# A change to a kernel

A Trainium2 kernel in raw Bass. Each change is traced through the code before it is run; then its result is given, and at the end why.

## The inputs

From the reference program:

~~~python
D_MODEL = 2048
BATCH = 1
SEQ = 256
DEPTH = 1
CHUNK = 64
Q_BLOCK = 2 * CHUNK
MIX_WIDTH = D_MODEL
ATTN_WIDTH = MIX_WIDTH // 2
ATTN_HEADS = 8
ATTN_HEAD_DIM = ATTN_WIDTH // ATTN_HEADS
LRU_WIDTH = MIX_WIDTH - ATTN_WIDTH
LRU_BLOCKS = 8
LRU_BLOCK_DIM = LRU_WIDTH // LRU_BLOCKS
CONV_WIDTH = 4
LRU_C = 8.0
OFF_Q = 0
OFF_K = OFF_Q + ATTN_WIDTH
OFF_V = OFF_K + ATTN_WIDTH
OFF_F = OFF_V + ATTN_WIDTH
OFF_LX = OFF_F + ATTN_HEADS
OFF_LY = OFF_LX + LRU_WIDTH
IN_COLS = OFF_LY + LRU_WIDTH
PEER_HEADS = 8
PEER_N_KEYS = 128
PEER_N_EXPERTS = PEER_N_KEYS * PEER_N_KEYS
PEER_QUERY_DIM = 256
PEER_HALF = PEER_QUERY_DIM // 2
PEER_TOPK = 16
PEER_TOKEN_BLOCK = 128
N_ADA = 6
EPS = 1e-6
DEPTH_2 = 2
N_A = DEPTH_2 // 2
N_B = DEPTH_2 - N_A
SSM_WIDTH = D_MODEL
SSM_GROUP = 16
SSM_GROUPS = SSM_WIDTH // SSM_GROUP
SSM_STATE = 64
N_HEADS = 16
N_KV = 4
HPG = N_HEADS // N_KV
HEAD_DIM = D_MODEL // N_HEADS
ATT_WIDTH = N_HEADS * HEAD_DIM
N_BRANCH = 3
CMP_LEN = 32
CMP_STRIDE = 16
def setup_inputs(seed=0):
    out = dict(first_inputs(seed))
    for name, value in second_inputs(seed + 1).items():
        if name != "x":
            out[name + "_2"] = value
    return out
def setup_inputs(seed=0):
    import zlib
    import numpy as np
    out = dict(_drawn_inputs(seed))
    spreads = {}
    factors = {'conv_b': 3.9,
     'lru_b_a': 8.0,
     'lru_b_x': 8.0,
     'g_attn_out': 2.811,
     'norm_g_2': 8.0,
     'mod_b_2': 8.0,
     'ssm_lam_re_2': 8.0,
     'ssm_b_re_2': 2.834,
     'ssm_b_im_2': 2.784,
     'ssm_c_re_2': 2.868,
     'ssm_c_im_2': 2.815,
     'ssm_b_glu_2': 8.0,
     'kv_norm_g_2': 8.0,
     'kv_mod_b_2': 8.0,
     'cmp_pe_2': 23.472,
     'cmp_b1_2': 39.889,
     'cmp_b2_2': 64.0,
     'final_norm_g_2': 8.179}
    for name, (base, spread) in spreads.items():
        noise = np.random.default_rng([zlib.crc32(name.encode()), seed]).standard_normal(out[name].shape)
        drawn = base * np.exp(spread * noise) if base else spread * noise
        out[name] = __import__('jax').numpy.asarray(drawn.astype(out[name].dtype))
    for name, factor in factors.items():
        out[name] = (out[name] * factor).astype(out[name].dtype)
    return out
~~~

## The kernel

This version passes the check below. Parts that the changes do not touch are left out, as marked.

~~~python
import concourse.bass as bass
from concourse import mybir
from contextlib import ExitStack
import numpy as np
F32 = mybir.dt.float32
F32R = mybir.dt.float32r
BF16 = mybir.dt.bfloat16
U32 = mybir.dt.uint32
I32 = mybir.dt.int32
ALU = mybir.AluOpType
ACT = mybir.ActivationFunctionType
AX = mybir.AxisListType.X
P = 128
T = 256
D = 2048
KT = D // P
# ... lines 17 to 61 left out
    before = list(BANK_USES)[:list(BANK_USES).index(stage)]
    return 1 + sum(BANK_USES[b][m % 4 // 2] for b in before) + m // 4 + 1
def use_of(stage, i, pos):
    return CHUNK0[stage] // R + (STAGES[stage][0] // R) * i + pos // R
VEC = [("b_ada", 96), ("b_mod2", 128), ("g_mix", 16), ("g_ffn", 16),
       ("g_final", 16), ("g_merge", 16), ("g_l0", 16), ("g_l1", 16), ("g_kv", 16), ("g_final2", 16),
       ("conv_w", 32), ("conv_b", 8), ("lru_b_a", 8), ("lru_b_x", 8), ("lru_lambda", 8), ("ssm_d", 16),
       ("b_glu", 16), ("cmp_b1", 2), ("cmp_b2", 2), ("cmp_pe", 64), ("lam_re", 64), ("lam_im", 64), ("c_col", 16)]
VOFF = {}
for _name, _n in VEC:
    VOFF[_name] = sum(n for m, n in VEC if m in VOFF)
NVEC = sum(n for _, n in VEC)
def build(nc, a):
    ctx = ExitStack()
    with ctx:
        def sb(name, shape, dt=F32):
            return ctx.enter_context(nc.sbuf_tensor(name, shape, dt))
        def sem(name):
# ... lines 80 to 90 stand in the diff
        hots = ExitStack()
        with hots:
            hotA = hots.enter_context(nc.sbuf_tensor("hotA", [P, 4, 8, P], F32))
            hotB = hots.enter_context(nc.sbuf_tensor("hotB", [P, 4, 8, P], F32))
        experts = ExitStack()
        with experts:
            Ghi = experts.enter_context(nc.sbuf_tensor("Ghi", [P, 8, T], F32R))
            Glo = experts.enter_context(nc.sbuf_tensor("Glo", [P, 8, T], F32R))
            vhi = experts.enter_context(nc.sbuf_tensor("vhi", [P, 2, 2, 512], F32R))
            vlo = experts.enter_context(nc.sbuf_tensor("vlo", [P, 2, 2, 512], F32R))
            y = experts.enter_context(nc.sbuf_tensor("y", [P, 2, D], F32))
        Hhi = sb("Hhi", [P, KT, T], F32R)
        Hlo = sb("Hlo", [P, KT, T], F32R)
        whi = sb("whi", [P, 2, 8, P], F32R)
        wlo = sb("wlo", [P, 2, 8, P], F32R)
        early_g = y[:, 0, 0:4 * T].rearrange("p (a b) -> p a b", a=4)
        vec = sb("vec", [P, NVEC])
        mod_ab = sb("mod_ab", [P, 2, 224])
        mod = mod_ab[:, 0]
        sums = sb("sums", [P, R, 2])
        head_sums = sb("head_sums", [P, 2, 3])
        gain = sb("gain", [P, 5, KT])
        cond = sb("cond", [P, D])
        cst = sb("cst", [P, 2])
        ident = sb("ident", [P, P])
        ones = sb("ones", [P, T])
        iota_t = sb("iota_t", [P, T])
        cmp_neg = sb("cmp_neg", [P, 2, NCMP])
        cmp_one = sb("cmp_one", [P, 2, NCMP])
        in16 = sb("in16", [P, 8])
        par16 = sb("par16", [P, 2])
        in64 = sb("in64", [P, 2])
        neg64 = sb("neg64", [P, 2])
        ident16 = sb("ident16", [P, P], BF16)
        causal16 = sb("causal16", [P, P], BF16)
        iota16b = sb("iota16b", [P, P], BF16)
# ... lines 127 to 141 stand in the diff
        WB = ctx.enter_context(nc.psum_tensor("work_b", [P, 512], F32))
        WC = ctx.enter_context(nc.psum_tensor("work_c", [P, 512], F32))
        WD = ctx.enter_context(nc.psum_tensor("work_d", [P, 512], F32))
        def V(name, n=None):
            o = VOFF[name]
            return vec[:, o:o + (n or dict(VEC)[name])]
        class Region:
            def __init__(self, at=0):
                self.at = at
            def __call__(self, *shape, parts=P, dt=None):
                n = int(np.prod(shape))
                v = arena[0:parts, self.at:self.at + n]
                self.at += n
                assert self.at <= NA, self.at
                if dt is not None:
                    v = v.bitcast(dt)
                if len(shape) == 1:
                    return v
                names = "abcdef"[:len(shape)]
                return v.rearrange(f"p ({' '.join(names)}) -> p {' '.join(names)}",
                                   **{k: s for k, s in zip(names[1:], shape[1:])})
        r = Region()
# ... lines 164 to 169 left out
        PT = r(3, P)
        xc, rg, ig, ut, at_, t1, t2, gx = [r(T) for _ in range(8)]
        gate_w = r(2, P)
        w_f = Region(18568)(KT, 8)
        rowmax, rowsum, rowrec = r(2), r(2), r(2)
        sp8, lam_t = r(2, 8), r(3, 8)
        fl = r(6, T, parts=8)
        cm = r(2, T, parts=8)
        SQ = Region(14472)(KT, T)
        itmp = Region(14472)(T, dt=I32)
        SQ2 = Region()(KT, T)
        rstd1 = hotA[:, 0, 0:2, :].rearrange("p a b -> p (a b)")
        b_f = sb("b_f", [8, 1])
        r = Region()
        cols = r(2, T)
        weight = var[:, 0]
        peer_sums = sd[:, 0, 0:16].rearrange("p (a b) -> p a b", a=2)
# ... lines 187 to 197 stand in the diff
        Qp = r(2, T)
        S4 = r(4, P)
        v1f, v2f = r(TOPK), r(TOPK)
        i1u, i2u = r(TOPK, dt=U32), r(TOPK, dt=U32)
        i1f, i2f = r(TOPK), r(TOPK)
        cand = r(TOPK, TOPK)
        vs = r(TOPK)
        ic, ich, icl = r(TOPK, dt=U32), r(TOPK, dt=U32), r(TOPK, dt=U32)
        chf, clf = r(TOPK), r(TOPK)
        hot1, hot2 = r(TOPK, TOPK), r(TOPK, TOPK)
        picked = r(3, 2, HEADS, TOPK)
        pmax, psum_, prec = r(2, HEADS), r(2, HEADS), r(2, HEADS)
        r = Region()
        Y = r(KT, T)
        SZ = r(KT, T)
        BB = r(2, KT, 64)
        theta = r(PAIRS + 4)
        mag = r(PAIRS)
        disc = arena[:, 2 * KT * T:r.at]
        CC = r(2, PAIRS, 16)
        ssm_at = r.at
# ... lines 219 to 228 left out
        r = Region()
# ... lines 230 to 233 left out
        disc_in = arena[:, 0:r.at]
        pe_ = [r(PAIRS) for _ in range(3)]
        e = [r(KT, 64) for _ in range(3)]
        assert r.at <= 2 * KT * T
        r = Region(ssm_at - 2 * PAIRS * 16)
        e += [r(KT, 64) for _ in range(4)]
        assert r.at <= 14472
        r = Region()
# ... lines 242 to 247 left out
        nsa_at = r.at
        W1 = [r(CMP_L, P), H[:].rearrange("p a b -> p (a b)").rearrange("p (a b) -> p a b", b=P)]
# ... lines 250 to 252 left out
        r = Region(nsa_at)
# ... lines 254 to 261 left out
        SZn = H[:, 0:6, :].rearrange("p (a b) c -> p a b c", a=2)
# ... lines 263 to 266 left out
        bank_free = [sem(f"bank{i}_free") for i in range(4)]
# ... lines 268 to 270 left out
        vec_loaded = [sem(f"vec{i}_loaded") for i in range(2)]
        vec_free = [sem(f"vec{i}_free") for i in range(2)]
        prep_loaded = [sem(f"prep{i}_loaded") for i in range(2)]
        early_stored = [sem(f"early{i}_stored") for i in range(4)]
        stage_end = sem("stage_end")
        params = sem("params_loaded")
        vec_in = sem("vec_in")
        x_loaded = sem("x_loaded")
        S = {}
        def s(name):
            if name not in S:
                S[name] = sem(name)
            return S[name]
        for name in ("consts_ready cond_ready prod_ready biased merged_scaled "
                     "disc_e disc_saved c_col_ready scale_in_psum scale_row scale_col lam_ready cond_loaded disc_loaded w1b_used "
                     "squares_ready scaled_squares sums_ready var_ready sd_ready scaled_ready f_in_psum f_ready "
                     "log1p_ready gatew_loaded qk_ready vt_ready cm_ready scores_ready negmax_ready "
# ... lines 288 to 294 stand in the diff
                     "sn_in_psum negmax2 exps2 probs2 ptn_in_psum ptn_ready on_in_psum sz_ready combined "
                     "out_ready stored").split():
            s(name)
        block = ctx.enter_context(nc.Block())
        def meet(eng, state):
            eng.drain().then_inc(stage_end, 1)
            state[0] += 4
            eng.wait_ge(stage_end, state[0])
        GRANTED = dict(pe=('gates_in_psum', 's_in_psum', 'on_in_psum'), act=('attn_ready', 'pt_ready', 'lru_u_ready'),
                       dve=('lru_done', 's_ready', 'g_ready', 'combined'))
        NORMS = dict(mix=0, merged=1, ffn=2, final=3, l0=4, l1=5, final2=6)
        def loaded(eng, stage, i, pos):
            eng.wait_ge(slot_loaded[pos % R], 16 * (use_of(stage, i, pos) + 1))
        LATE = dict(ssm_out=0, kv=16, nsa=40, w_o=104)
        def half_of(stage, c, half):
            return 2 * (LATE[stage] + c) + half
        def late_product(eng, stage, c):
            eng.wait_ge(s("half_done"), half_of(stage, c, 1) + 3)
# ... lines 313 to 318 left out
        def _(sp):
# ... lines 320 to 323 left out
            def plain(stage, src, at=0):
                body, n = STAGES[stage][0:2]
                with sp.Fori(0, n) as i:
                    for pos in range(body):
                        load(stage, i, pos, src[at + body * i + pos])
# ... lines 329 to 366 left out
            sp.wait_ge(s("g_ready"), 33)
# ... lines 368 to 391 left out
            for j in range(4):
                sp.wait_ge(s("out_ready"), 4 * j + 4)
                sp.dma_start(a["out"][:, 4 * j:4 * j + 4, :], SQ[:, 4 * j:4 * j + 4, :]).then_inc(s("stored"), 16)
            sp.wait_ge(s("stored"), 64)
        @block.tensor
        def _(pe):
            mm = nc.tensor.matmul
            met = [0]
            uses = [0, 0, 0, 0]
            def gemm(stage, i, pos, out, bank, need=None, rhs=H, halves=(0, 1)):
                if need is not None:
                    pe.wait_ge(bank_free[bank], need + 1)
                if 0 in halves:
                    loaded(pe, stage, i, pos)
                for half in halves:
                    for k in range(8 * half, 8 * half + 8):
                        last = mm(out, ring[:, pos % R, k, :], rhs[:, k, :], start=(k == 0), stop=(k == KT - 1))
# ... lines 409 to 432 stand in the diff
                for half in halves:
                    n = half_of(stage, c, half)
                    pe.wait_ge(s("whi_ready"), n + 1)
                    for k in range(8):
                        kk = 8 * half + k
                        if rows is not None:
                            pe.wait_ge(s("h_ready"), rows + kk + 1)
                        mm(out, whi[:, half, k, :], Hhi[:, kk, :], start=(kk == 0), stop=False)
                        mm(out, whi[:, half, k, :], Hlo[:, kk, :], start=False, stop=False)
                    pe.wait_ge(s("wlo_ready"), n + 1)
                    for k in range(8):
                        kk = 8 * half + k
                        last = mm(out, wlo[:, half, k, :], Hhi[:, kk, :], start=False, stop=(kk == KT - 1))
                        if half == 1 and k == 0:
                            last.then_inc(slot_free[pos % R], 1)
                    last.then_inc(s("half_done"), 1)
            def gemm_rows(stage, i, g, db, hf, before, part=0):
                pos = AT[stage, "peer_v", 8 * g + 2 * db + hf] if stage == "early" else 8 + 2 * db + hf
                pair = banks[2 * (db % 2):2 * (db % 2) + 2]
                if hf == 0:
                    for th in range(2):
                        b = 2 * (db % 2) + th
                        pe.wait_ge(bank_free[b], uses[b] + before + db // 2 + 1)
                for half in range(2):
                    q = (16 * g if stage == "early" else 80 + 32 * i) + 4 * db + 2 * hf + half
                    pe.wait_ge(s("vhi_ready"), q + 1)
                    for th in range(2):
                        tok = slice(P * th, P * th + P)
                        for k in range(2):
                            n = 4 * hf + 2 * half + k
                            if db == 0 and th == 0:
                                pe.wait_ge(s("g_ready"), 8 * g + n + 2)
                            mm(pair[th][:], G_hi[part][:, n, tok], vhi[:, half, k, :], start=(n == 0), stop=False)
                            mm(pair[th][:], G_lo[part][:, n, tok], vhi[:, half, k, :], start=False, stop=False)
                    pe.wait_ge(s("vlo_ready"), q + 1)
# ... lines 468 to 474 left out
                    last.then_inc(s("v_used"), 1)
# ... lines 476 to 498 left out
            def plain(stage, rhs=H):
# ... lines 500 to 523 left out
            for b in range(4):
                pe.wait_ge(s("scale_row"), b + 1)
                for j in range(4 * b, 4 * b + 4):
                    last = mm(WB[:, j:j + 1], scale_row[:, j, :], ones[0:1, 0:1], start=True, stop=True)
# ... lines 528 to 530 left out
            for k in range(KT):
                last = mm(WB[0:8, 0:T], w_f[:, k, :], H[:, k, :], start=(k == 0), stop=(k == KT - 1))
# ... lines 533 to 620 left out
            def spread_tokens(u):
                h = u % 4
                pe.wait_ge(s("hot_ready"), u + 1)
                for m in (2 * u, 2 * u + 1):
                    pe.wait_ge(s("spread_copied"), m + 1)
                    bank = (WA, WB, WC)[m % 3]
                    for j in range(4):
                        last = mm(bank[:, P * j:P * j + P], hotA[:, h, 4 * (m % 2) + j, :], hotB[:, h, 4 * (m % 2) + j, :],
                                  start=True, stop=True)
                    last.then_inc(s("hot_used"), 1)
# ... lines 631 to 642 left out
            pe.wait_ge(s("flo_ready"), 4)
# ... lines 644 to 651 left out
            pe.wait_ge(s("y_done"), 1)
            for k in range(KT):
                pe.wait_ge(bank_free[k % 4], uses[k % 4] + k // 4 + 1)
                for th in range(2):
                    last = nc.tensor.transpose(banks[k % 4][:, P * th:P * th + P], y[:, th, P * k:P * k + P], ident[:])
                last.then_inc(s("y_turned"), 1)
# ... lines 658 to 724 left out
            pe.sem_inc(s("half_done"), 2)
            for g in range(16):
                gemm_split("ssm_out", 0, 3 * (g // 2) + g % 2, g, banks[g % 4][:, 0:T], g % 4, uses[g % 4] + g // 4,
                           rows=0 if g == 0 else None)
# ... lines 729 to 732 left out
            for c in range(24):
                gemm_split("kv", c // 8, c % 8, c, banks[c % 4][:, 0:T], c % 4, uses[c % 4] + c // 4,
                           rows=KT if c == 0 else None)
# ... lines 736 to 767 left out
            for k in range(KT):
                pe.wait_ge(s("h_ready"), 2 * KT + k + 1)
# ... lines 770 to 827 left out
            for c in range(16):
                gemm_split("w_o", c // 8, c % 8, c, banks[c % 4][:, 0:T], c % 4, uses[c % 4] + c // 4,
                           rows=3 * KT if c == 0 else None)
# ... lines 831 to 835 left out
        def _(act):
            A = nc.scalar.activation
            met = [0]
            def vec_sum(i, pos, n, col, half):
                act.wait_ge(s("prod_ready"), 2 * (8 * i + n) + half + 1)
                w = ring[:, pos % R, 8 * half:8 * half + 8, :].rearrange("p k n -> p (k n)")
                A(w, w, ACT.Copy, accum_out=mod_ab[:, half, bass.ds(col, 1)])
                if half == 1:
                    act.drain().then_inc(slot_free[pos % R], 1)
            def high(stage, i, pos, c, halves=(0, 1)):
                if 0 in halves:
                    loaded(act, stage, i, pos)
                for half in halves:
                    act.wait_ge(s("half_done"), half_of(stage, c, half) + 1)
                    A(whi[:, half], ring[:, pos % R, 8 * half:8 * half + 8, :], ACT.Copy).then_inc(s("whi_ready"), 1)
            def norm_high(call, bias):
                for k in range(KT):
                    act.wait_ge(s("scaled_ready"), KT * call + k + 1)
                    A(Hhi[:, k, :], SQ[:, k, :], ACT.Identity, bias=bias[:, k:k + 1]).then_inc(s("hhi_ready"), 1)
# ... lines 855 to 857 left out
            def new_squares(stage, p):
                for m in range(*PIECES[p]):
                    act.wait_ge(bank_free[m % 4], tile_done(stage, m))
# ... lines 861 to 866 left out
            def norm_bias(call, bias):
                for k in range(KT):
                    act.wait_ge(s("scaled_ready"), KT * call + k + 1)
                    A(H[:, k, :], SQ[:, k, :], ACT.Identity, bias=bias[:, k:k + 1]).then_inc(s("biased"), 1)
            for name in GRANTED["act"]:
                act.sem_inc(s(name), 1)
            for b in range(4):
                act.sem_inc(bank_free[b], 1)
# ... lines 875 to 888 left out
            for b in range(4):
                act.wait_ge(s("scale_in_psum"), b + 1)
                A(scale_row[:, 4 * b:4 * b + 4, :], banks[b][0:1, :].rearrange("p (a b) -> p a b", a=4), ACT.Copy)\
                    .then_inc(s("scale_row"), 1)
# ... lines 893 to 906 left out
            with act.Fori(0, HEADS) as i:
                product(act, "heads", i, 3)
                A(Qh, banks[0][:, 0:T], ACT.Copy, scale=SCALE)
                A(Kh, banks[0][:, T:2 * T], ACT.Copy).then_inc(bank_free[0], 1)
# ... lines 911 to 924 left out
                A(VTh, banks[1][:, 0:T], ACT.Copy)
                act.drain().then_inc(s("vt_ready"), 1)
                act.wait_ge(s("vrows_in_psum"), i + 1)
                A(Vr.rearrange("p a b -> p (a b)"), banks[1][:, T:2 * T], ACT.Copy).then_inc(s("vrows_ready"), 1)
                act.drain().then_inc(bank_free[1], 1)
                act.wait_ge(s("pt_in_psum"), i + 1)
                A(PT.rearrange("p a b -> p (a b)"), WB[:, 0:3 * P], ACT.Copy).then_inc(s("pt_ready"), 1)
# ... lines 932 to 935 left out
                A(LY, banks[3][:, 0:T], ACT.Gelu_apprx_tanh).then_inc(bank_free[3], 1)
                act.drain().then_inc(s("ly_ready"), 1)
                act.wait_ge(s("attn_in_psum"), i + 1)
                A(M[:, bass.ds(i, 1), :], WA[:, 0:T], ACT.Copy).then_inc(s("attn_ready"), 1)
# ... lines 940 to 947 left out
            act.dma_start(disc_in, a["disc_in"]).then_inc(s("ssm_loaded"), 16)
            act.wait_ge(s("ssm_loaded"), 16)
            A(pst, pst, ACT.Exp)
            A(bst_, bst_, ACT.Exp)
            act.drain().then_inc(s("disc_a"), 1)
            act.wait_ge(s("disc_b"), 1)
# ... lines 954 to 959 left out
            act.drain().then_inc(s("disc_c"), 1)
            act.wait_ge(s("disc_done"), 1)
# ... lines 962 to 969 left out
            def early_hidden(stage, i, pos, n, buf, use, bank):
                product(act, stage, i, pos)
                act.wait_ge(early_stored[buf], 16 * (use + 1))
                A(early_g[:, buf, :], banks[bank][:, 0:T], ACT.Gelu_apprx_tanh).then_inc(bank_free[bank], 1)
                act.drain().then_inc(s("early_gelu"), 1)
                act.wait_ge(s("early_gelu"), n + 1)
                act.dma_start(a["early_n"][n], early_g[:, buf, :]).then_inc(early_stored[buf], 16)
            with act.Fori(0, 2) as i:
                for h in range(4):
                    n = 4 * i + h
                    act.wait_ge(s("s_in_psum"), n + 1)
                    for half in range(2):
                        product(act, "topk", i, 5 * h + half)
                        A(Qp[:, half, :], banks[half][:, 0:T], ACT.Copy).then_inc(bank_free[half], 1)
# ... lines 984 to 993 left out
            for w in range(3):
                A((cols[:, 0, :], cols[:, 1, :], weight)[w], (WA, WB, WC)[w][:, 0:T], ACT.Copy)
            meet(act, met)
            act.dma_start(cond[:], a["c2"].broadcast_to([P, D])).then_inc(s("cond_loaded"), 16)
            act.sem_inc(s("spread_copied"), 3)
# ... lines 999 to 1002 left out
            def copy_tokens(m):
                act.wait_ge(s("hot_used"), m + 1)
# ... lines 1005 to 1007 left out
                A(spread[:, block % 2, :, 4 * (m % 16):4 * (m % 16) + 4],
                  (WA, WB, WC)[m % 3][:].rearrange("p (t j) -> p j t", j=P), ACT.Copy).then_inc(s("spread_copied"), 1)
                if m % 16 == 15:
                    act.drain().then_inc(s("block_copied"), 1)
                    act.wait_ge(s("block_copied"), block + 1)
# ... lines 1013 to 1017 left out
            def early_high(g, n):
                act.wait_ge(s("weighed"), 8 * g + n + 1)
                A(G_hi[g % 2][:, n, :], hid[:, g % 2, n, :], ACT.Copy).then_inc(s("ghi_ready"), 1)
            def v_high(stage, i, q, half, pos):
                if half == 0:
                    loaded(act, stage, i, pos)
                act.wait_ge(s("v_used"), q + half + 1)
                A(vhi[:, half], v_half(pos, half), ACT.Copy).then_inc(s("vhi_ready"), 1)
# ... lines 1026 to 1041 left out
            for b in range(4):
                act.wait_ge(early_stored[b], 16 * 9)
            for g in range(4):
                for j in range(8):
                    for half in range(2):
                        if g + j > 0:
                            v_high("early", 0, 16 * g + 2 * j, half, AT["early", "peer_v", 8 * g + j])
                    if g < 3:
                        early_high(g + 1, j)
                    if j == 1 and g < 2:
                        act.wait_ge(s("g_ready"), 8 * g + 9)
                        load_prep(g + 2)
                    if g == 2 and j % 2 == 1:
                        m = j // 2
                        A(Fhi[:, 4 * m:4 * m + 4, :], H[:, 4 * m:4 * m + 4, :], ACT.Copy).then_inc(s("fhi_ready"), 1)
            with act.Fori(0, 12) as i:
                act.dma_start(Wg[:, 0].rearrange("p a b c -> p a (b c)"), a["dense"][i + 4]).then_inc(prep_loaded[0], 16)
# ... lines 1059 to 1065 stand in the diff
                    A(Ghi[:, n, :], GL[:, n % 2, :], ACT.Copy).then_inc(s("ghi_ready"), 1)
                def half_high(c, half):
                    v_high("peer", i, 64 + 32 * i + 2 * c, half, c)
# ... lines 1069 to 1079 stand in the diff
                        half_high(c, half)
            for p, (lo, hi) in enumerate(PIECES):
                new_squares("turn", p)
                if p == 0:
                    act.dma_start(disc, a["disc"]).then_inc(s("disc_loaded"), 16)
                    act.dma_start(CC, a["ssm_c"]).then_inc(s("disc_loaded"), 16)
                for k in range(lo, hi):
                    A(SQ2[:, k, :], x[:, k, :], ACT.Square, scale=V("g_final")[:, k:k + 1]).then_inc(s("scaled_squares"), 1)
            norm_sqrt("final")
            norm_sqrt("l0")
            norm_bias(2, mod[:, 96:112])
            act.wait_ge(s("disc_loaded"), 32)
            meet(act, met)
            def table(duo, par, n, free):
                act.wait_ge(s("frac_ready"), n + 1)
                if free is not None:
# ... lines 1096 to 1101 left out
            def u_out(i, t):
                product(act, "ssm", i, 2 * t)
                act.wait_ge(s("y_read"), 2 * i + t + 1)
                A(Us[:, t % 2, :], banks[2 * t % 4][:, 0:T], ACT.Copy).then_inc(bank_free[2 * t % 4], 1)
                act.drain().then_inc(s("u_ready"), 1)
            def ssm_tile(i, t, first=False, last=False):
# ... lines 1108 to 1114 left out
                A(SZ[:, bass.ds(tile, 1), :], banks[b][:, 0:T], ACT.Silu).then_inc(bank_free[b], 1)
# ... lines 1116 to 1124 left out
            for j in range(4):
                A(Y[:, 4 * j:4 * j + 4, :], Y[:, 4 * j:4 * j + 4, :], ACT.Gelu_apprx_tanh).then_inc(s("y_gelu"), 1)
            for g in range(16):
                product(act, "glu", 0, GLU_W[g])
                act.wait_ge(s("glu_free"), g + 1)
                A(glt[:, g % 2, :], banks[g % 4][:, 0:T], ACT.Sigmoid,
                  bias=V("b_glu")[:, g:g + 1]).then_inc(bank_free[g % 4], 1)
                act.drain().then_inc(s("sig_ready"), 1)
                if g > 0:
                    act.wait_ge(s("sz_made"), g)
                    A(Hhi[:, g - 1, :], SZ[:, g - 1, :], ACT.Copy).then_inc(s("hhi_ready"), 1)
                if g == 14:
                    high("ssm_out", 0, 0, 0)
            act.wait_ge(s("sz_made"), 16)
            A(Hhi[:, 15, :], SZ[:, 15, :], ACT.Copy).then_inc(s("hhi_ready"), 1)
# ... lines 1140 to 1151 left out
            for c in range(25):
                if 0 < c < 24:
                    high("kv", c // 8, c % 8, c)
                if c > 0:
                    late_product(act, "kv", c - 1)
                    A(KVT[:, c - 1, :], banks[(c - 1) % 4][:, 0:T], ACT.Copy).then_inc(bank_free[(c - 1) % 4], 1)
                    act.drain().then_inc(s("kv_ready"), 1)
            for g in range(KV):
                act.wait_ge(s("vr_in_psum"), g + 1)
                A(VR[:, g].rearrange("p a b c -> p (a b c)"), (WA, WB)[g % 2][:], ACT.Copy).then_inc(s("vr_ready"), 1)
            norm_high(4, mod[:, 144:160])
            for b in range(2):
                act.wait_ge(s("b1e_ready"), 1)
                A(GC, WC[:, 64 * b:64 * b + KV * NCMP], ACT.Gelu_apprx_tanh, bias=b1e[:, b:b + 1])\
# ... lines 1166 to 1171 left out
            A(VCr[0:NCMP].rearrange("p a b -> p (a b)"), WA[0:NCMP, :], ACT.Copy)
# ... lines 1173 to 1175 left out
            def nsa_group(g, last=False):
                def q_out(hh):
                    late_product(act, "nsa", 16 * g + hh)
                    A(Qg[:, hh, :], banks[hh][:, 0:T], ACT.Copy, scale=SCALE).then_inc(bank_free[hh], 1)
                    act.drain().then_inc(s("q_ready2"), 1)
                def z_silu(hh, br):
                    c = 4 + 3 * hh + br
                    late_product(act, "nsa", 16 * g + c)
                    A(SZn[:, hh % 2, br, :], banks[c % 4][:, 0:T], ACT.Silu).then_inc(bank_free[c % 4], 1)
# ... lines 1185 to 1195 left out
                for hh in range(HPG):
# ... lines 1197 to 1215 left out
                    for br in range(2):
                        A(PTn[:, br].rearrange("p a b -> p (a b)"), (WA, WB)[br][:, 0:3 * P], ACT.Copy)
                    A(PTc[0:NCMP].rearrange("p a b -> p (a b)"), WC[0:NCMP, 0:T], ACT.Copy)
# ... lines 1219 to 1234 left out
            for j in range(8):
                A(Hhi[:, 2 * j:2 * j + 2, :], O[:, 2 * j:2 * j + 2, :], ACT.Copy).then_inc(s("hhi_ready"), 2)
# ... lines 1237 to 1247 left out
        def _(dve):
            v = nc.vector
            met = [0]
            def vec_sum(stage, i, pos, col, half):
# ... lines 1252 to 1254 left out
                v.tensor_tensor_reduce(w, w, cond[:, D // 2 * half:D // 2 * half + D // 2], 1.0, 0.0, ALU.mult, ALU.add,
# ... lines 1256 to 1262 left out
            def low(stage, pos, c, halves=(0, 1)):
                for half in halves:
                    dve.wait_ge(s("whi_ready"), half_of(stage, c, half) + 1)
                    v.tensor_tensor(wlo[:, half], ring[:, pos % R, 8 * half:8 * half + 8, :], whi[:, half].bitcast(F32),
                                    ALU.subtract).then_inc(s("wlo_ready"), 1)
            def norm_low(src, g, bias, rows):
                for k in range(KT + 2):
# ... lines 1270 to 1272 left out
                    if k >= 2:
                        dve.wait_ge(s("hhi_ready"), rows + k - 1)
                        v.scalar_tensor_tensor(Hlo[:, k - 2, :], SQ[:, k - 2, :], bias[:, k - 2:k - 1],
                                               Hhi[:, k - 2, :].bitcast(F32), ALU.add, ALU.subtract)\
                            .then_inc(s("h_ready"), 1)
            def norm_rstd(name, width):
# ... lines 1279 to 1281 left out
                for g in range(groups):
                    v.tensor_scalar(var[:, g], (WA, WB)[g][:, 0:T], 1.0 / width, EPS, ALU.mult, ALU.add)
# ... lines 1284 to 1294 left out
            def modulated_gain(n, g, scale):
                v.tensor_scalar(gain[:, n, :], scale, 1.0, None, ALU.add)
# ... lines 1297 to 1299 left out
            def take_mod(lo, hi):
                dve.drain()
                v.tensor_tensor(mod[:, lo:hi], mod[:, lo:hi], mod_ab[:, 1, lo:hi], ALU.add)
                dve.drain()
                v.tensor_tensor(mod[:, lo:hi], mod[:, lo:hi],
                                vec[:, VOFF["b_ada"] + lo:VOFF["b_ada"] + hi], ALU.add)
                dve.drain()
            def residual(stage, i, g, pos, gate):
                product(dve, stage, i, pos)
                m = 8 * i + g
                v.scalar_tensor_tensor(x[:, bass.ds(m, 1), :], banks[g % 4][:, 0:T], gate[:, bass.ds(m, 1)],
                                       x[:, bass.ds(m, 1), :], ALU.mult, ALU.add).then_inc(bank_free[g % 4], 1)
# ... lines 1312 to 1327 left out
            v.tensor_tensor(mod[:, 16:32], WB[:, 0:KT], vec[:, VOFF["b_ada"] + 16:VOFF["b_ada"] + 32], ALU.add)
# ... lines 1329 to 1336 left out
            v.tensor_tensor(sp8[:, 0, :], sp8[:, 0, :], lam_t[:, 2, :], ALU.add)
# ... lines 1338 to 1342 left out
            v.tensor_scalar(fl[:, 0, :], WB[0:8, 0:T], b_f[:, 0:1], None, ALU.add).then_inc(s("f_ready"), 1)
# ... lines 1344 to 1349 left out
            v.tensor_tensor_scan(fl[:, 5, :], ones[0:8, :], fl[:, 4, :], 0.0, ALU.mult, ALU.add)
# ... lines 1351 to 1354 left out
            with dve.Fori(0, HEADS) as i:
# ... lines 1356 to 1359 left out
                v.tensor_copy(LX[:, 3:3 + T], banks[2][:, 0:T]).then_inc(bank_free[2], 1)
                dve.drain()
                v.tensor_scalar(xc, LX[:, 0:T], conv_w[:, bass.ds(i, 1), 0], V("conv_b")[:, bass.ds(i, 1)],
                                ALU.mult, ALU.add)
                for w in range(1, 4):
                    dve.drain()
                    v.scalar_tensor_tensor(xc, LX[:, w:w + T], conv_w[:, bass.ds(i, 1), w], xc, ALU.mult, ALU.add)
                dve.drain().then_inc(s("xc_ready"), 1)
                whole_vec("heads", i, 2, 32 + 3 * i)
                for n in range(3):
                    dve.wait_ge(head_loaded[n], 16 * (i + 1))
                    for half in range(2):
                        w = head_vec[:, n, D // 2 * half:D // 2 * half + D // 2]
                        ins = v.tensor_tensor_reduce(w, w, cond[:, D // 2 * half:D // 2 * half + D // 2], 1.0, 0.0,
                                                     ALU.mult, ALU.add, accum_out=head_sums[:, half, n:n + 1])
# ... lines 1375 to 1384 left out
                v.tensor_scalar(t1, ut, 1.0, None, ALU.add)
# ... lines 1386 to 1399 left out
                v.tensor_tensor_scan(t1, at_, gx, 0.0, ALU.mult, ALU.add)
# ... lines 1401 to 1407 left out
            norm_scale(H, M, V("g_merge"), groups=2)
            dve.drain().then_inc(s("merged_scaled"), 1)
            lr, li = bl[:, 0], bl[:, 1]
            for g in range(16):
# ... lines 1412 to 1415 left out
                if g == 8:
                    dve.wait_ge(s("disc_c"), 1)
# ... lines 1418 to 1428 left out
                if g == 10:
                    tt(e[0], e[0], e[1], ALU.add)
# ... lines 1431 to 1441 left out
                if g == 12:
                    tt(BB[:, 0], BB[:, 0], e[1], ALU.subtract)
                    tt(BB[:, 1], BB[:, 1], e[2], ALU.add)
                    dve.drain().then_inc(s("disc_done"), 1)
# ... lines 1446 to 1461 left out
            with dve.Fori(0, HEADS) as i:
# ... lines 1463 to 1465 left out
                for tt in range(2):
# ... lines 1467 to 1471 left out
                    v.tensor_tensor(cand, v1f.unsqueeze(2).broadcast_to([P, TOPK, TOPK]),
                                    v2f.unsqueeze(1).broadcast_to([P, TOPK, TOPK]), ALU.add)
# ... lines 1474 to 1488 left out
                    for w, hot in enumerate((hot1, hot2)):
                        v.tensor_reduce(picked[:, w, tt, bass.ds(i, 1), :].rearrange("p a b -> p (a b)"), hot, AX, ALU.add)
# ... lines 1491 to 1499 left out
            v.tensor_reduce(psum_, picked[:, 2], AX, ALU.add)
# ... lines 1501 to 1510 left out
            for u in range(32):
                h = u % 4
                if u >= 4:
                    dve.wait_ge(s("hot_used"), 2 * u - 6)
# ... lines 1515 to 1521 left out
            def v_low(q, half, pos):
                dve.wait_ge(s("vhi_ready"), q + half + 1)
                v.tensor_tensor(vlo[:, half], v_half(pos, half), vhi[:, half].bitcast(F32), ALU.subtract)\
                    .then_inc(s("vlo_ready"), 1)
            def add_rows(q, db):
                dve.wait_ge(s("v_used"), q + 4 * db + 6)
                for th in range(2):
                    part = y[:, th, 512 * db:512 * db + 512]
                    v.tensor_tensor(part, banks[2 * (db % 2) + th][:], part, ALU.add)\
                        .then_inc(bank_free[2 * (db % 2) + th], 1)
            def early_weigh(g, n):
                h = hid[:, g % 2, n, :].rearrange("p (a b) -> p a b", a=4)
                v.tensor_tensor(h, h, Wg[:, g % 2, :, n, :], ALU.mult).then_inc(s("weighed"), 1)
            def early_low(g, n):
                dve.wait_ge(s("ghi_ready"), 8 * g + n + 1)
                v.tensor_tensor(G_lo[g % 2][:, n, :], hid[:, g % 2, n, :], G_hi[g % 2][:, n, :].bitcast(F32), ALU.subtract)\
                    .then_inc(s("g_ready"), 1)
# ... lines 1539 to 1543 left out
            dve.wait_ge(s("y_clear"), 1)
            for g in range(4):
                for j in range(8):
# ... lines 1547 to 1558 left out
                    if g == 2 and j % 2 == 1:
                        m = j // 2
                        dve.wait_ge(s("fhi_ready"), m + 1)
                        v.tensor_tensor(Flo[:, 4 * m:4 * m + 4, :], H[:, 4 * m:4 * m + 4, :],
                                        Fhi[:, 4 * m:4 * m + 4, :].bitcast(F32), ALU.subtract).then_inc(s("flo_ready"), 1)
                if g < 3:
                    early_low(g + 1, 7)
                    add_rows(16 * g, 3)
            for b in range(2):
                dve.sem_inc(vec_free[b], 1)
            with dve.Fori(0, 12) as i:
                def weigh(n):
                    b = GL[:, n % 2, :].rearrange("p (a b) -> p a b", a=4)
                    if n == 0:
                        dve.wait_ge(prep_loaded[0], 64 + 16 * (i + 1))
                    dve.wait_ge(s("gelu_ready"), 8 * i + n + 1)
                    v.tensor_tensor(b, b, Wg[:, 0, :, n, :], ALU.mult).then_inc(s("weighed"), 1)
                def gelu_low(n):
                    dve.wait_ge(s("ghi_ready"), 32 + 8 * i + n + 1)
# ... lines 1578 to 1583 stand in the diff
                    if half == 0:
                        dve.wait_ge(vec_loaded[n % 2], 64 * i + 16 * (n // 2 + 1))
                    w = vbuf[:, n % 2, D // 2 * half:D // 2 * half + D // 2]
                    ins = v.tensor_tensor_reduce(w, w, cond[:, D // 2 * half:D // 2 * half + D // 2], 1.0, 0.0,
                                                 ALU.mult, ALU.add, accum_out=peer_sums[:, half, n:n + 1])
                    if half == 1:
                        ins.then_inc(vec_free[n % 2], 1)
                for half in range(2):
                    half_low(0, half)
                add_rows(32 * i + 48, 3)
# ... lines 1594 to 1603 stand in the diff
                    vector((c - 1) // 2, (c - 1) % 2)
                    half_low(c, 1)
                    if c % 2 == 0:
                        add_rows(64 + 32 * i + 16, c // 2 - 5)
                vector(7, 1)
                dve.drain()
                v.tensor_copy(mod_ab[:, :, bass.ds(100 + 8 * i, 8)], peer_sums)
            add_rows(64 + 32 * 11 + 16, 3)
            dve.drain().then_inc(s("y_done"), 1)
            for k in range(KT):
                dve.wait_ge(s("y_turned"), k + 1)
                v.scalar_tensor_tensor(x[:, k, :], banks[k % 4][:, 0:T], mod[:, 80 + k:81 + k], x[:, k, :],
                                       ALU.mult, ALU.add).then_inc(bank_free[k % 4], 1)
            take_mod(96, 196)
            modulated_gain(2, V("g_l0"), mod[:, 112:128])
            v.tensor_tensor(gain[:, 2, :], gain[:, 2, :], V("g_final"), ALU.mult)
            dve.wait_ge(s("sums_ready"), NORMS["final"] + 1)
            v.tensor_scalar(var[:, 0], WA[:, 0:T], 1.0 / D, EPS, ALU.mult, ALU.add)
# ... lines 1622 to 1627 left out
            v.tensor_scalar(var[:, 1], var[:, 1], 1.0 / D, EPS, ALU.mult, ALU.add)
# ... lines 1629 to 1637 left out
            def fraction(tile, duo):
                for k in range(2):
                    angle = theta[:, bass.ds(4 * tile + 2 * duo + k, 1)]
                    v.tensor_scalar(ph[duo][:, k, :], iota_t[:], angle, None, ALU.mult)
                    v.tensor_scalar(P1[:, k, :], iota_t[:], angle, MAGIC, ALU.mult, ALU.add)
# ... lines 1643 to 1645 left out
            def y_out(i, t):
                tile = 2 * i + t
                dve.wait_ge(s("y_pair"), 4 * tile + 9)
                v.scalar_tensor_tensor(Y[:, bass.ds(tile, 1), :], Us[:, t % 2, :], V("ssm_d")[:, bass.ds(tile, 1)],
                                       WC[:, 0:T], ALU.mult, ALU.add)
                dve.drain().then_inc(s("y_read"), 1)
            def ssm_tile(i, t, first=False, last=False):
                tile = 2 * i + t
                for j in range(4):
# ... lines 1655 to 1661 left out
                    v.tensor_tensor(bu[:, 0, :], P1[:, 0, :], P2[:, 1, :], ALU.add)
# ... lines 1663 to 1666 left out
                    for ri in range(2):
                        scan = v.tensor_tensor_scan(Z[:, j % 2, ri, :], m, bu[:, ri, :], 0.0, ALU.mult, ALU.add)
# ... lines 1669 to 1685 left out
            def gated_low(k):
                dve.wait_ge(s("hhi_ready"), k + 1)
                v.tensor_tensor(Hlo[:, k, :], SZ[:, k, :], Hhi[:, k, :].bitcast(F32), ALU.subtract)\
                    .then_inc(s("h_ready"), 1)
            for g in range(16):
# ... lines 1691 to 1693 left out
                v.tensor_tensor(SZ[:, g, :], P2[:, g % 2, :], SZ[:, g, :], ALU.mult).then_inc(s("sz_made"), 1)
# ... lines 1695 to 1701 left out
            def late_residual(stage, g, gate):
                late_product(dve, stage, g)
                v.scalar_tensor_tensor(x[:, g, :], banks[g % 4][:, 0:T], gate[:, g:g + 1], x[:, g, :],
                                       ALU.mult, ALU.add).then_inc(bank_free[g % 4], 1)
# ... lines 1706 to 1723 left out
            v.tensor_tensor(b1e, WC[:, 128:130], V("cmp_b1"), ALU.add).then_inc(s("b1e_ready"), 1)
            meet(dve, met)
            gates = GT.rearrange("p t (b n) -> p t b n", b=3)
            def nsa_group(g, last=False):
# ... lines 1728 to 1733 left out
                for hh in range(HPG):
# ... lines 1735 to 1772 left out
                    v.tensor_tensor(ot[:, 0, :], ot[:, 0, :], ot[:, 1, :], ALU.add)
                    dve.drain()
                    v.tensor_tensor(O[:, bass.ds(n, 1), :], ot[:, 0, :], ot[:, 2, :], ALU.add)
# ... lines 1776 to 1786 left out
            for j in range(8):
                dve.wait_ge(s("hhi_ready"), 3 * KT + 2 * j + 2)
                v.tensor_tensor(Hlo[:, 2 * j:2 * j + 2, :], O[:, 2 * j:2 * j + 2, :],
                                Hhi[:, 2 * j:2 * j + 2, :].bitcast(F32), ALU.subtract).then_inc(s("h_ready"), 2)
# ... lines 1791 to 1801 left out
        def _(pool):
# ... lines 1803 to 1827 left out
            gp.tensor_tensor(par16[:], i16[:, :, 0], i16[:, :, 1], ALU.add)
            gp.tensor_scalar(neg64[:], in64[:], -1.0, None, ALU.mult)
            for k in (2, 3):
                pool.drain()
                gp.tensor_tensor(par16[:], par16[:], i16[:, :, k], ALU.add)
# ... lines 1833 to 1837 left out
            pool.wait_ge(s("disc_a"), 1)
# ... lines 1839 to 1847 left out
            tt(e[4], e[4], e[5], ALU.add)
            pool.drain().then_inc(s("disc_e"), 1)
            for ang, tmp in ((e[1], e[2]), (pe_[1], pe_[2])):
                gp.tensor_scalar(ang, ang, 1.0 / (2 * np.pi), None, ALU.mult)
                pool.drain()
                gp.tensor_scalar(tmp, ang, MAGIC, None, ALU.add)
# ... lines 1854 to 1860 left out
            pool.drain().then_inc(s("disc_b"), 1)
# ... lines 1862 to 1874 left out
            pool.sem_inc(s("v_used"), 2)
# ... lines 1876 to 1879 left out
            pool.drain().then_inc(s("y_clear"), 1)
# ... lines 1881 to 1896 left out
            def ssm_tile(i, t, last=False):
                tile = 2 * i + t
                for j in range(4):
# ... lines 1900 to 1906 left out
                    gp.tensor_tensor(X[:, j % 2, 1, :], Q2[:, 0, :], Q1[:, 1, :], ALU.add)
# ... lines 1908 to 2001 left out
~~~

## The check

Each version is built for the chip and then run in the instruction-level simulator with its race detector on. The run must end, and the outputs must be finite and agree with the reference within bounds. A version can fail by a data race, a semaphore race, a deadlock, NaN or inf, wrong values, a read of memory that it has not written, or a refusal by the build. The simulator fills memory that was never written with NaN and refuses most reads of bytes that still belong to an earlier tile.

## Change 1, to the kernel above

~~~diff
--- before.py
+++ after.py
@@ -80,11 +80,6 @@
             return ctx.enter_context(nc.semaphore(name))
         ring = sb("ring", [P, R, KT, P])
         x = sb("x", [P, KT, T])
-        rows = ExitStack()
-        with rows:
-            H = rows.enter_context(nc.sbuf_tensor("H", [P, KT, T], F32))
-        Flo = sb("Flo", [P, KT, T], F32R)
-        scale_row = H[0:1, 0:8, :].rearrange("p a (b c) -> p (a b) c", b=2)
         beside = ExitStack()
         with beside:
             head_vec = beside.enter_context(nc.sbuf_tensor("head_vec", [P, 3, D], F32))
@@ -127,15 +122,21 @@
         var = sb("var", [P, 2, T])
         sd = sb("sd", [P, 2, T])
         rstd = sb("rstd", [P, 2, T])
+        rows = ExitStack()
+        with rows:
+            H = rows.enter_context(nc.sbuf_tensor("H", [P, KT, T], F32))
+        scale_row = H[0:1, 0:8, :].rearrange("p a (b c) -> p (a b) c", b=2)
         NA = 18800
         BELOW = 2 * T + 2 * (8 * T + 4 * 512)
         shared = ExitStack()
         with shared:
+            shared.enter_context(nc.sbuf_tensor("under_arena", [P, KT, T], F32))
             arena = shared.enter_context(nc.sbuf_tensor("arena", [P, NA], F32))
+        FF = sb("FF", [P, 2, KT, T], F32R)
+        Flo, Fhi = FF[:, 0], FF[:, 1]
         below = sb("below", [P, BELOW])
         Ghi2 = sb("Ghi2", [P, 8, T], F32R)
         Glo2 = sb("Glo2", [P, 8, T], F32R)
-        Fhi = sb("Fhi", [P, KT, T], F32R)
         above = sb("above", [P, NA - BELOW - 32 * T])
         banks = [ctx.enter_context(nc.psum_tensor(f"bank{i}", [P, 512], F32)) for i in range(4)]
         WA = ctx.enter_context(nc.psum_tensor("work_a", [P, 512], F32))
@@ -187,11 +188,11 @@
         GL = rstd
         spread_at = r.at
         spread = r(2, P, 64)
-        r = Region(spread_at)
+        r = Region(16 * T + spread_at)
         hid = r(2, 8, T)
         Wg = r(2, 4, 8, 64)
         vbuf = hid.rearrange("p a b c -> p a (b c)")
-        assert r.at == BELOW
+        assert r.at == 16 * T + BELOW
         G_hi, G_lo = [Ghi, Ghi2], [Glo, Glo2]
         r = Region(5 * T)
         k12 = r(2, HEADS, P)
@@ -288,7 +289,7 @@
                      "exps_ready probs_ready xc_ready gates_in_psum lru_u_ready lru_t_ready lru_sq_ready "
                      "ly_ready lru_done vrows_in_psum vrows_ready pt_in_psum pt_ready attn_in_psum attn_ready "
                      "k_loaded peerq_ready s_in_psum s_ready vs_ready vs_exp picked_ready cols_in_psum hot_ready "
-                     "fhi_ready flo_ready hot_used spread_copied block_copied early_gelu gelu_ready weighed ghi_ready g_ready vhi_ready vlo_ready v_used y_done y_turned y_clear sz_made hhi_ready h_ready whi_ready wlo_ready half_done ssm_loaded disc_a disc_b disc_c disc_done "
+                     "fhi_ready flo_ready hot_used spread_copied hidden_summed block_copied early_gelu gelu_ready low_copied weighed ghi_ready g_ready vhi_ready vlo_ready v_used y_done y_turned y_clear sz_made hhi_ready h_ready whi_ready wlo_ready half_done ssm_loaded disc_a disc_b disc_c disc_done "
                      "masks_built u_ready bu_in_psum bu_read frac_ready table_ready z_ready q_ready "
                      "y_pair gelu_free glu_free y_read y_gelu sig_ready w1_loaded kv_ready vr_in_psum vr_ready "
                      "b1e_ready cmp_gelu cmp2_in_psum kc_ready vc_in_psum gt_in_psum vg_ready q_ready2 "
@@ -409,24 +410,25 @@
                 if 1 in halves:
                     last.then_inc(slot_free[pos % R], 1)
             def gemm_experts(i, n, before):
-                out = banks[n % 4][:, 0:T]
+                bank = banks[n % 4]
                 pe.wait_ge(bank_free[n % 4], uses[n % 4] + before + n // 4 + 1)
                 for half in range(2):
                     q = 64 + 32 * i + 2 * n + half
                     u_hi, u_lo = [w[:, half].rearrange("p k n -> p (k n)").rearrange("p (k n) -> p k n", k=8)
                                   for w in (vhi, vlo)]
+                    def by_high(k):
+                        kk = 8 * half + k
+                        return mm(bank[:].rearrange("p (a b) -> p a b", a=2), u_hi[:, k, :], FF[:, :, kk, :],
+                                  start=(kk == 0), stop=(kk == KT - 1))
                     pe.wait_ge(s("vhi_ready"), q + 1)
-                    for k in range(8):
-                        kk = 8 * half + k
-                        mm(out, u_hi[:, k, :], Fhi[:, kk, :], start=(kk == 0), stop=False)
-                        mm(out, u_hi[:, k, :], Flo[:, kk, :], start=False, stop=False)
+                    for k in range(7):
+                        by_high(k)
                     pe.wait_ge(s("vlo_ready"), q + 1)
                     for k in range(8):
-                        kk = 8 * half + k
-                        last = mm(out, u_lo[:, k, :], Fhi[:, kk, :], start=False, stop=(kk == KT - 1))
+                        last = mm(bank[:, T:2 * T], u_lo[:, k, :], Fhi[:, 8 * half + k, :], start=False, stop=False)
                         if half == 1 and k == 0:
                             last.then_inc(slot_free[n % R], 1)
-                    last.then_inc(s("v_used"), 1)
+                    by_high(7).then_inc(s("v_used"), 1)
             def gemm_split(stage, i, pos, c, out, bank, need=None, halves=(0, 1), rows=None):
                 if need is not None:
                     pe.wait_ge(bank_free[bank], need + 1)
@@ -1059,7 +1061,9 @@
                 def gelu(n):
                     act.wait_ge(s("v_used"), 64 + 32 * i + 2 * n + 2 + 2)
                     act.wait_ge(s("gelu_free"), 8 * i + n + 1)
-                    A(GL[:, n % 2, :], banks[n % 4][:, 0:T], ACT.Gelu_apprx_tanh).then_inc(bank_free[n % 4], 1)
+                    A(GL[:, n % 2, :], banks[n % 4][:, 0:T], ACT.Copy).then_inc(s("low_copied"), 1)
+                    act.wait_ge(s("hidden_summed"), 8 * i + n + 1)
+                    A(GL[:, n % 2, :], GL[:, n % 2, :], ACT.Gelu_apprx_tanh)
                     act.drain().then_inc(s("gelu_ready"), 1)
                 def gelu_high(n):
                     act.wait_ge(s("weighed"), 32 + 8 * i + n + 1)
@@ -1069,11 +1073,11 @@
                 for half in range(2):
                     half_high(0, half)
                 for n in range(8):
-                    for half in range(2):
-                        half_high(n + 1, half)
-                    gelu(n)
+                    half_high(n + 1, 0)
                     if n > 0:
                         gelu_high(n - 1)
+                    half_high(n + 1, 1)
+                    gelu(n)
                 gelu_high(7)
                 for c in range(9, 16):
                     for half in range(2):
@@ -1578,6 +1582,11 @@
                     v.tensor_tensor(Glo[:, n, :], GL[:, n % 2, :], Ghi[:, n, :].bitcast(F32), ALU.subtract)\
                         .then_inc(s("g_ready"), 1)
                     dve.drain().then_inc(s("gelu_free"), 1)
+                def hidden_sum(n):
+                    dve.wait_ge(s("low_copied"), 8 * i + n + 1)
+                    v.tensor_tensor(GL[:, n % 2, :], banks[n % 4][:, T:2 * T], GL[:, n % 2, :], ALU.add)\
+                        .then_inc(bank_free[n % 4], 1)
+                    dve.drain().then_inc(s("hidden_summed"), 1)
                 def half_low(c, half):
                     v_low(64 + 32 * i + 2 * c, half, c)
                 def vector(n, half):
@@ -1594,10 +1603,11 @@
                 for n in range(8):
                     half_low(n + 1, 0)
                     vector(n // 2, n % 2)
-                    half_low(n + 1, 1)
-                    weigh(n)
                     if n > 0:
                         gelu_low(n - 1)
+                    half_low(n + 1, 1)
+                    hidden_sum(n)
+                    weigh(n)
                 gelu_low(7)
                 for c in range(9, 16):
                     half_low(c, 0)
~~~

### Trace

1. Hunks, in order.
   - H leaves the front of SBUF; the separate `Flo` goes.
   - H is re-made after `rstd`. `under_arena` [P,16,256] is put before `arena`. `FF` [P,2,16,256] F32R gives `Flo` and `Fhi`. The old `Fhi` goes.
   - hid, Wg and vbuf start at `16 * T + spread_at`, and the assert changes with them.
   - Two semaphores are named: `hidden_summed`, `low_copied`.
   - `gemm_experts`: one 512-column matmul per k for the high weights, low matmuls into `bank[:, T:2 * T]`, `by_high(7)` last.
   - ACT `gelu`: Copy, wait, in-place Gelu. `gelu_high(n - 1)` moves between the two `half_high` calls.
   - DVE: `hidden_sum(n)` added before `weigh(n)`; `gelu_low(n - 1)` moves ahead of `half_low(n + 1, 1)`.

2. Layout, in units of T=256 words. The `rows` stack closes after H, so `under_arena` takes H's 16T. The arena follows, and both are released. FF (32T) then covers H (Flo) and arena 0..16T (Fhi). `below` is 2T + 16T + 4096 words = 34T, so arena 16T..50T; Ghi2 50T..58T; Glo2 58T..66T; `above` is 18800-8704-8192 = 1904 words from 66T=16896, ending at 18800. Size unchanged: H/Flo plus arena before, under_arena plus arena now. The space is the same.

3. The assert: the spread takes 2\*128\*64 = 64T, and the old assert with BELOW=34T forces spread_at = 2T. hid is 18T..34T, Wg (4096 words) 34T..50T, end 50T = 16T + BELOW. It holds, and Wg meets Ghi2 without overlap.

4. Does Wg now hit a live spread? spread[:,0] is 2T..34T and spread[:,1] is 34T..66T. Wg used to lie in the first half, now in the second, where block 3 (m=48..63) is staged. The wait in front of `load_prep(0)` is left out. The shape helps: `Wg = r(2, 4, 8, 64)` takes 4 groups of 64 tokens, and each spread block holds 64 tokens (`4 * (m % 16)`). So a prep load reads what all four blocks stored, and a passing kernel must already have those stores complete, which ends the reads of both halves. hid stays within spread[:,0]. Ghi2 and Glo2 stay inside the second half.

5. Fhi at arena 0..16T is written by ACT at g == 2. Former contents: cols (0..2T), read while hots were made, and spread block 2. Both are dead after step 4's stores. hid begins at 18T, so live hid is not touched. Flo over H is written by `v.tensor_tensor(Flo[...], H[...], Fhi...)` after `fhi_ready`, the same bytes element for element, so ACT has read H's piece first.

6. After the loop, who overwrites Fhi? `SQ2 = Region()(KT, T)` is arena 0..16T, a new overlap with Fhi. ACT writes it only after `act.wait_ge(bank_free[m % 4], tile_done(stage, m))` for the turn. That increment comes from DVE after `y_turned`, a TensorE increment that follows every `gemm_experts`, and matmuls complete in program order. H rewritten by `norm_bias(2, ...)` is later still. disc starts at 32T, over the ends of vbuf and Wg; DVE read those before `y_done`. Ordered.

7. Operands of the wide matmul. `FF[:, :, kk, :]` is [128,2,256]: steps 16T and 1 within the partition row, 512 moving columns, the limit. Output `bank[:]` as [128,2,256] is 512 fp32, one 2 KiB bank. Stationary is [128,128] F32R as before. Element (a=0) gives u_hi·Flo in 0:T, (a=1) gives u_hi·Fhi in T:2T. u_lo·Fhi is added to T:2T. The sum of halves has the same three terms as before.

8. Flags. Half 0: k=0 start=True clears the bank and writes all 512 columns; k=1..6 add; u_lo k=0..7 with start=False add to T:2T, whose bits are set; by_high(7) adds. Half 1: kk=8..14, lows, then kk=15 with stop=True last. The Trainium skill's PSUM page says a matmul without first_mm adds where the bit is set, so no partial sum is lost. No other group opens in that bank meanwhile.

9. Is vhi released early? `by_high(7).then_inc(s("v_used"), 1)` sits on the last reader of vhi[:,half], and the vlo reads are ahead of it in order. `slot_free` is raised after `vlo_ready`, which means DVE has read the ring, and ACT read it before. Closed.

10. Counts for ACT/DVE, i=0.
    - n=0: ACT half_high(1,0), half_high(1,1), then gelu(0) waits v_used 68 = 2 initial + 66, both halves of tile 0. These need vhi/vlo of (0,0),(0,1), made before the loop. Copy raises `low_copied` to 1. DVE: half_low(1,0), vector, half_low(1,1), hidden_sum(0) waits 1, raises bank_free[0] and `hidden_summed`=1, then weigh waits `gelu_ready`=1. ACT's Gelu waits `hidden_summed`=1. No cycle.
    - n=1: ACT half_high(2,0) waits v_used 69 = 67 done, tile 1 half 0, whose vlo exists. gelu_high(0) waits weighed 33, given by weigh(0). DVE gelu_low(0) waits ghi_ready 33. Then half_high(2,1), half_low(2,1), gelu(1).
    - n=7: the same, then gelu_high(7)/gelu_low(7) before c=9. gemm_rows on c=8 has its vhi and vlo from n=7, and g_ready from the low calls.

11. Could the moved gelu_low deadlock with half_high? ACT's gelu_high(n-1) needs only weigh(n-1), from DVE's previous trip. DVE's gelu_low(n-1) needs ACT past half_high(n+1,0), which needs tile n half 0 in PE; its vlo was issued in DVE's trip n-1, and its bank needs hidden_sum(n-4). All lie behind.

12. GL slots: Copy(n) waits `gelu_free` 8i+n+1, as before. The initial increments are left out, but the wait is unchanged; at n=2 gelu_low(0) was already issued in trip 1, earlier than formerly. ACT's own gelu_high(n-2) read has finished, because gelu_low(n-2) waited for its increment. DVE writes GL after `low_copied`; ACT rereads after the drained `hidden_summed`; DVE weighs after the drained `gelu_ready`. Every handover has a wait.

13. PSUM collision on one bank: ACT reads 0:T, and DVE reads T:2T only after `low_copied`, attached to the Copy. PE gets the bank after `bank_free`, attached to DVE's add. One increment per tile remains, so the counts `before + n // 4 + 1` are unchanged. DVE has one PSUM and one SBUF input, legal.

14. Ghi overwritten too soon? gelu_high(0) now follows gelu(0) and half_high(2,0), so tile 0 of this i is done in PE and hence all rows of the previous i. Wg[:,0] is reloaded at the next trip, after ACT's gelu_high(7) saw weighed of weigh(7). Closed.

15. Weighing. No fault is found. The riskiest access is the moved Wg/Fhi placement over the spread and SQ2; the Wg part rests on Wg gathering all four stored token blocks, the SQ2 part on the `tile_done` wait. The remaining doubt is in unprinted load waits and the semaphore limit with two more names. The forecast is a pass.

Verdict before the run: it passes the check (chance of passing: 85 in 100).

### Result

The version passed the check. It also gave the right result on a Trainium2 chip.

## Why change 1 passed

A near version read memory that it had not written, or went out of bounds:

~~~text
RuntimeError: Attempt to read data for sbuf tensor FF (id: 42) accessed memory that's potentially conflicting with
  - Flo (line 78, 
~~~

From that version to this one:

~~~diff
--- before.py
+++ after.py
@@ -123,11 +123,7 @@
         sd = sb("sd", [P, 2, T])
         rstd = sb("rstd", [P, 2, T])
-        wide = ExitStack()
-        with wide:
-            FF = wide.enter_context(nc.sbuf_tensor("FF", [P, 2, KT, T], F32R))
         rows = ExitStack()
         with rows:
             H = rows.enter_context(nc.sbuf_tensor("H", [P, KT, T], F32))
-        Flo = sb("Flo", [P, KT, T], F32R)
         scale_row = H[0:1, 0:8, :].rearrange("p a (b c) -> p (a b) c", b=2)
         NA = 18800
@@ -135,6 +131,8 @@
         shared = ExitStack()
         with shared:
+            shared.enter_context(nc.sbuf_tensor("under_arena", [P, KT, T], F32))
             arena = shared.enter_context(nc.sbuf_tensor("arena", [P, NA], F32))
-        Fhi = sb("Fhi", [P, KT, T], F32R)
+        FF = sb("FF", [P, 2, KT, T], F32R)
+        Flo, Fhi = FF[:, 0], FF[:, 1]
         below = sb("below", [P, BELOW])
         Ghi2 = sb("Ghi2", [P, 8, T], F32R)
@@ -1076,9 +1074,9 @@
                     half_high(0, half)
                 for n in range(8):
-                    for half in range(2):
-                        half_high(n + 1, half)
-                    gelu(n)
+                    half_high(n + 1, 0)
                     if n > 0:
                         gelu_high(n - 1)
+                    half_high(n + 1, 1)
+                    gelu(n)
                 gelu_high(7)
                 for c in range(9, 16):
~~~

The wide matmul reads both halves of one tensor: `FF[:, :, kk, :]`. The bytes must have been written under that tensor's name. `Flo, Fhi = FF[:, 0], FF[:, 1]` secures it: ACT's copy into `Fhi[...]` and DVE's subtraction into `Flo[...]` are writes to FF, complete before `flo_ready` reaches 4. The near version allocated FF, released it, and made `Flo = sb(...)` and `Fhi = sb(...)` separate tensors over what the allocation order suggests are the same bytes. Its message says a read of FF met bytes "potentially conflicting with" Flo. The rule, that most reads may not touch bytes another tensor owns, comes from the check and the message. Harm to a chip from that aliasing alone is not run.

`under_arena` keeps the arena 16T higher, so FF can cover H's old place plus arena 0..16T.

A second weak place is the ACT order. DVE runs `gelu_low(n - 1)` before `hidden_sum(n)`. The near version ran `gelu(n)` before `gelu_high(n - 1)`. At n=1, i=0, `gelu(1)` would wait for `hidden_summed` 2, while DVE waited for `ghi_ready` 33, which ACT had yet to raise: by the code a deadlock, not run, since the read failed first. Here `gelu_high(n - 1)` precedes `gelu(n)`.

The trace in hindsight. The forecast was right. Steps 10 and 11 closed the ACT/DVE cycle, and steps 7 and 8 the wide matmul's shape and flags. The trace treated FF's halves as `Flo` and `Fhi` in step 2, yet never asked under which name the bytes are written, the point on which the near version failed. False step: 6, "over the ends of vbuf and Wg". `disc` starts at 32T and, with BB's 8T, passes 40T by theta and mag, so it covers vbuf's end but Wg's beginning (34T on). Steps 4, 6 and 12 lean on left-out lines: the wait before `load_prep(0)`, the `BANK_USES` that `tile_done` sums, the initial `gelu_free`. The pass settles the build doubt about semaphores, and the correct chip run is evidence beyond the simulator.

To carry over. When one operand is widened to span two buffers that overlay released memory, check that every writer reaches those bytes through the tensor the reader names. When a new engine-to-engine handover is added inside a paired loop, check that both engines order the old and new handovers alike.
